# A change to a kernel

A Trainium2 kernel in Tile. Each change is traced through the code before it is run; then its result is given, and at the end why.

## The inputs

From the reference program:

~~~python
D_MODEL = 1024
BATCH = 1
SEQ = 1024
DEPTH = 1
CHUNK = 64
D_MIX = D_MODEL
HEAD_DIM = 64
N_HEADS_A = 8
N_HEADS_B = 8
D_A = N_HEADS_A * HEAD_DIM
D_B = N_HEADS_B * HEAD_DIM
SG_BLOCK = 128
Q_BLOCK = 128
D_FF = 2816
CONV_W = 3
EPS = 1e-6
D_IN = 2 * D_A + 3 * D_B + N_HEADS_B
DEPTH_2 = 2
GRID_W = 64
CTX_LEN = 256
A_HEADS = D_MODEL // (2 * HEAD_DIM)
A_WIDTH = A_HEADS * 2 * HEAD_DIM
A_IN_WIDTH = 4 * A_WIDTH
B_HEADS = D_MODEL // HEAD_DIM
B_KV_HEADS = 4
B_GROUP = B_HEADS // B_KV_HEADS
B_WIDTH = B_HEADS * HEAD_DIM
B_KV_WIDTH = B_KV_HEADS * HEAD_DIM
B_IN_WIDTH = 2 * B_WIDTH + 2 * B_KV_WIDTH
MIX_WIDTH = A_WIDTH
WINDOW = 128
BAND = Q_BLOCK + 2 * WINDOW
ROPE_THETA = 10000.0
NORM_EPS = 1e-6
SUBLN_EPS = 1e-5
NEG_INF = -1e30
ATTN_SCALE = HEAD_DIM ** -0.5
N_A_LAYERS = (DEPTH_2 + 1) // 2
N_B_LAYERS = DEPTH_2 // 2
_drawn_inputs = setup_inputs
def setup_inputs(seed=0):
    out = dict(first_inputs(seed))
    for name, value in second_inputs(seed + 1).items():
        if name != "x":
            out[name + "_2"] = value
    return out
def setup_inputs(seed=0):
    import zlib
    import numpy as np
    out = dict(_drawn_inputs(seed))
    spreads = {}
    factors = {'norm_mix_g': 3.295,
     'sg_ln_g': 7.86,
     'norm_ffn_g': 4.504,
     'b_conv': 4.303,
     'norm_final_g': 2.705,
     'b_mod_2': 4.468,
     'norm_g_2': 5.507,
     'a_lambda_q1_2': 7.545,
     'a_lambda_k1_2': 8.0,
     'a_subln_g_2': 7.719,
     'b_sink_2': 8.0,
     'final_g_2': 2.742}
    for name, (base, spread) in spreads.items():
        noise = np.random.default_rng([zlib.crc32(name.encode()), seed]).standard_normal(out[name].shape)
        drawn = base * np.exp(spread * noise) if base else spread * noise
        out[name] = __import__('jax').numpy.asarray(drawn.astype(out[name].dtype))
    for name, factor in factors.items():
        out[name] = (out[name] * factor).astype(out[name].dtype)
    return out
~~~

## The kernel

This version passes the check below. Parts that the changes do not touch are left out, as marked.

~~~python
from contextlib import ExitStack
import numpy as np
import concourse.bass as bass
import concourse.tile as tile
from concourse import mybir
F32 = mybir.dt.float32
F32R = mybir.dt.float32r
AF = mybir.ActivationFunctionType
ALU = mybir.AluOpType
AX = mybir.AxisListType
PSUM = bass.MemoryType.PSUM
DRAM = bass.MemoryType.DRAM
P = 128
T = 1024
D = 1024
KC = D // P
NB = T // P
CTX = 256
TT = CTX + T
# ... lines 20 to 22 left out
BIG_NEG = -3.0e38
# ... lines 24 to 26 left out
def body(tc, a, stop=None):
    nc = tc.nc
    top = ExitStack()
    with top:
        cp = top.enter_context(tc.tile_pool(name="const", bufs=1))
        ps = top.enter_context(tc.tile_pool(name="ps", bufs=1, space=PSUM))
        dr = top.enter_context(tc.tile_pool(name="dr", bufs=1, space=DRAM))
        prog = Prog(tc, nc, a, cp, ps, dr, stop)
        prog.run()
        prog.xpool.close()
        prog.wstack.close()
def weave(*lists):
    steps = sorted(((i + 0.5) / len(l), j, i) for j, l in enumerate(lists) for i in range(len(l)))
    for _, j, i in steps:
        lists[j][i]()
class Prog:
    def __init__(self, tc, nc, a, cp, ps, dr, stop):
        self.tc, self.nc, self.a, self.cp, self.ps, self.dr, self.stop = tc, nc, a, cp, ps, dr, stop
    def pool(self, name, bufs=1, side=None):
        return self.tc.tile_pool(name=name, bufs=bufs, side=side, reuse_waits="tile")
    def big(self):
        return self.ps.tile([P, 1024], F32, tag="big", name="big", bufs=2)
    def sm(self):
        return self.ps.tile([P, 512], F32, tag="sm", name="sm", bufs=3)
    def acc(self):
        return self.ps.tile([P, 512], F32, tag="acc", name="accp", bufs=1)
# ... lines 53 to 75 stand in the diff
            self.mods.append(self.cp.tile([P, 24, 2], F32, name=f"mod{l}"))
        self.bmod = [self.const(f"b_mod{l}", (P, 24)) for l in range(2)]
# ... lines 78 to 113 stand in the diff
            nc.scalar.copy(hi, tp)
            self.lo(nc.vector, lo, tp, hi)
            return
        t = pool.tile([P, 512], F32, tag="tt", name="tt", bufs=3)
        tv = t[:, 0:w]
        if len(tp.shape) == 3:
            tv = tv.rearrange("p (j q) -> p j q", j=tp.shape[1])
        nc.scalar.copy(tv, tp)
        if mode == 3:
            z = self.zero[:, 0:w]
            if len(tp.shape) == 3:
                z = z.rearrange("p (j q) -> p j q", j=tp.shape[1])
            nc.gpsimd.tensor_tensor(hi, tv, z, ALU.add)
# ... lines 127 to 138 stand in the diff
        out = self.sm()
        for t in range(n):
            self.nc.tensor.matmul(out[:, t:t + 1], acc[:, t * P:(t + 1) * P], self.ones[:, 0:1], start=True, stop=True)
        return out[:, 0:n]
    def rsqrt_tok(self, r, ms, div, eps):
        nc = self.nc
        nc.vector.tensor_scalar(r, ms, 1.0 / div, eps, op0=ALU.mult, op1=ALU.add)
        nc.scalar.activation(r, r, AF.Sqrt)
        nc.vector.reciprocal(r, r)
    def rows(self, pool, r, n):
        tp = self.sm()
        self.nc.tensor.transpose(tp[0:n, 0:P], r, self.ident)
        t = pool.tile([10, P], F32, tag="rows", name="rows", bufs=2)
# ... lines 152 to 156 left out
    def bcast(self, pool, out, r, n):
        t = self.rows(pool, r, n)
        for b0 in range(0, n, 4):
            b1 = min(b0 + 4, n)
            b = self.sm()
            self.spread(b, t, n, b0, b1)
            self.nc.scalar.copy(out[:, b0 * P:b1 * P], b[:, 0:(b1 - b0) * P])
    def dump(self, key):
        if self.stop == key:
            for k in range(KC):
                self.nc.sync.dma_start(self.a["out"][:, k, :], self.X[k])
# ... lines 168 to 177 left out
            return
        self.layer0()
        if self.dump("l0"):
            return
        self.layer1()
        if self.dump("l1"):
            return
        self.final()
    def mix(self):
        nc, a = self.nc, self.a
        self.xpool = ExitStack()
        qd = self.dr.tile([8, 2, 64, T], F32, name="qd")
# ... lines 190 to 201 stand in the diff
                    tp = self.sm()
                    for b in range(4):
                        nc.tensor.transpose(tp[:, b * P:(b + 1) * P], u[:, b0 + b, c * P:(c + 1) * P], self.ident)
# ... lines 205 to 214 stand in the diff
                    box["w"] = self.weights(a["w_out"][n][:, 0:4, :], [P, 4, P])
                wh, wl = box["w"]
                o = self.sm()
                sl = slice(h * 512, (h + 1) * 512)
                for i in range(4):
                    for j, (w, m) in enumerate(((wh, ca[i][0]), (wh, ca[i][1]), (wl, ca[i][0]))):
# ... lines 221 to 227 stand in the diff
                nc.scalar.copy(hi, ob[c])
                self.lo((nc.gpsimd, nc.vector)[c % 2], lo, ob[c], hi)
                cb.append((hi, lo))
            for n in range(KC):
                wh, wl = self.weights(a["w_out"][n][:, 4:8, :], [P, 4, P])
                o = self.big()
                self.gemm2(o, wh, wl, [x[0] for x in cb], [x[1] for x in cb])
                nc.vector.tensor_tensor(self.X[n], o, self.X[n], ALU.add)
    def gemm2(self, o, wh, wl, mh, ml):
        nc = self.nc
        n = len(mh)
        for i in range(n):
            for j, (w, m) in enumerate(((wh, mh[i]), (wh, ml[i]), (wl, mh[i]))):
                for h in (0, 512):
                    nc.tensor.matmul(o[:, h:h + 512], w[:, i, :], m[:, h:h + 512],
                                     start=(i == 0 and j == 0), stop=(i == n - 1 and j == 2))
    def mix_in(self, up, u, qd, kd, vd, cd):
        nc, a = self.nc, self.a
        with ExitStack() as st:
            hp = st.enter_context(self.pool("H"))
            hh = [hp.tile([P, T], F32R, name=f"hh{k}") for k in range(KC)]
            hl = [hp.tile([P, T], F32R, name=f"hl{k}") for k in range(KC)]
            rb = hp.tile([P, T], F32, name="rb")
# ... lines 251 to 277 stand in the diff
                fp = s2.enter_context(self.pool("fp"))
                lng = up.tile([P, 512], F32, name="lng")
                nc.gpsimd.dma_start(lng, a["ln_g"][0:1, :].broadcast_to([P, 512]))
                sgb = up.tile([P, 8], F32, name="sgb")
                nc.gpsimd.dma_start(sgb, a["sg_b"])
                sgh = up.tile([P, 8, P], F32R, name="sgh")
# ... lines 284 to 293 stand in the diff
                    v3 = vt.rearrange("p (h d) -> p h d", h=8)
                    nc.vector.reduce_sum(st_m[:, t, :], v3, axis=AX.X)
                    nc.vector.tensor_scalar(st_m[:, t, :], st_m[:, t, :], -1.0 / 64, None, op0=ALU.mult)
                    c3 = vc.rearrange("p (h d) -> p h d", h=8)
# ... lines 298 to 305 stand in the diff
                    nc.scalar.activation(vf, vf, AF.Sqrt)
                    nc.vector.reciprocal(vf, vf)
                    for t in range(t0, t0 + 4):
                        vc = vcs[t]
# ... lines 310 to 320 stand in the diff
                    v3 = vb.rearrange("p (h d) -> p h d", h=8)
# ... lines 322 to 344 stand in the diff
                    zh = fp.tile([P, T], F32R, tag="zh", name="zh", bufs=1)
                    zl = fp.tile([P, T], F32R, tag="zl", name="zl", bufs=1)
                    z = fp.tile([P, T], F32, tag="z", name="z", bufs=1)
                    nc.vector.tensor_tensor(z, o, rb, ALU.mult)
                    nc.scalar.copy(zh, z)
                    self.lo(nc.vector, zl, z, zh)
                    d = qd if n < 4 else kd
# ... lines 352 to 359 stand in the diff
        nc.gpsimd.dma_start(fb, self.a["f_b"])
        z = fp.tile([8, T], F32, tag="fz", name="fz")
        for h in (0, 1):
            sl = slice(h * 512, (h + 1) * 512)
            nc.scalar.copy(z[:, sl], o[h][32:40, :])
# ... lines 365 to 372 stand in the diff
        nc.vector.tensor_scalar(z, z, fb, 0.0, op0=ALU.add, op1=ALU.min)
        nc.vector.scalar_tensor_tensor(s, w, -1.0, s, op0=ALU.add, op1=ALU.add)
        nc.scalar.activation(c, w, AF.Ln)
        nc.vector.tensor_scalar(w, w, -1.0, 2.0, op0=ALU.mult, op1=ALU.add)
        nc.vector.tensor_tensor(s, s, w, ALU.mult)
        nc.vector.tensor_tensor(c, c, s, ALU.subtract)
        nc.vector.tensor_tensor(c, c, z, ALU.add)
        nc.vector.memset(w, 1.0)
# ... lines 381 to 395 stand in the diff
                v = sp.tile([P, NB, P], F32R, tag="v", name="v")
                bias = sp.tile([P, T], F32, tag="bias", name="bias")
                bd = sp.tile([P, NB, P], F32, tag="bd", name="bd", bufs=1)
                nc.sync.dma_start(q1.bitcast(F32), qd[h].rearrange("a d t -> (a d) t"))
                for x in (0, 64):
                    nc.sync.dma_start(k1[x:x + 64, :].bitcast(F32), kd[h, 0])
                    nc.sync.dma_start(k2[x:x + 64, :].bitcast(F32), kd[h, 1])
                nc.sync.dma_start(v.bitcast(F32), vd[h])
# ... lines 404 to 409 stand in the diff
    def fox_head(self, ap, head, state, obs):
        nc = self.nc
        h, q1, k1, k2, v, bias, bd = head
# ... lines 413 to 419 stand in the diff
                def one(j):
                    if j == 0:
                        box["o"] = self.acc()
                    o = box["o"]
                    x = P if j == nj - 1 else 0
                    for e in range(2):
                        nc.tensor.matmul(o[:, x:256], v[:, j, :], pt[j // 4][e][:, j % 4, x:256],
                                         start=(j == 0 and e == 0), stop=(j == nj - 1 and e == 1))
                def put():
                    o = box["o"]
                    t = ap.tile([64, 256], F32, tag="ot", name="ot")
                    nc.scalar.copy(t, o[64:128, 0:256])
                    r0 = 64 * (h % 2)
                    nc.vector.tensor_tensor(ob[r0:r0 + 64, i2 * 256:(i2 + 1) * 256], o[0:64, 0:256], t, ALU.add)
                return [lambda j=j: one(j) for j in range(nj)] + [put]
            for b in range(2):
                i = 2 * i2 + b
                p, steps = self.fox_rows(ap, i, q1, k1, k2, bias, bd)
                self.fox_slot(ap, state, steps)
                state["tr"] = [lambda j0=j0, p=p, i=i, b=b, pt=pt: self.fox_tr(ap, p, i, b, pt, j0) for j0 in range(0, i + 1, 4)]
                if b == 1:
                    state["next"] = av()
    def fox_slot(self, ap, state, steps):
        last = not steps
        av = state["av"]
# ... lines 445 to 451 stand in the diff
        if state["next"]:
            state["av"], state["next"] = state["next"], []
        if last:
            weave(state["av"])
    def fox_tr(self, ap, p, i, b, pt, j0):
        w = min(4, i + 1 - j0)
        tp = self.sm()
        for j in range(w):
            self.nc.tensor.transpose(tp[:, j * P:(j + 1) * P], p[:, (j0 + j) * P:(j0 + j + 1) * P], self.ident)
        t3 = tp[:, 0:w * P].rearrange("p (j q) -> p j q", j=w)
        dst = (slice(None), slice(0, w), slice(b * P, (b + 1) * P))
        self.split_t(ap, 0, t3, pt[j0 // 4][0][dst], pt[j0 // 4][1][dst], w * P)
    def fox_rows(self, ap, i, q1, k1, k2, bias, bd):
# ... lines 465 to 467 left out
        s = self.big()
# ... lines 469 to 476 left out
        def qk(c0, c1):
            for km, kk in enumerate((k1, k2)):
                nc.tensor.matmul(s[:, off + c0:off + c1], q1[:, i * P:(i + 1) * P], kk[:, c0:c1],
                                 start=(km == 0), stop=(km == 1))
        def soft():
            nc.vector.tensor_tensor_reduce(p[:, m:n], s[:, off + m:off + n], bd[:, i, :], op0=ALU.add, op1=ALU.max,
                                           scale=1.0, scalar=BIG_NEG, accum_out=mx[:, 0:1])
            if m:
                nc.vector.tensor_tensor_reduce(p[:, 0:m], s[:, off:off + m], bias[:, 0:m], op0=ALU.add, op1=ALU.max,
                                               scale=1.0, scalar=BIG_NEG, accum_out=mx[:, 1:2])
# ... lines 487 to 489 left out
            nc.scalar.activation(p[:, 0:n], p[:, 0:n], AF.Exp, bias=nb, scale=0.125, accum_out=r)
# ... lines 491 to 493 left out
        last = steps[-1]
        steps[-1] = lambda: (last(), soft())
        return p, steps
    def ffn(self):
        nc, a = self.nc, self.a
        with ExitStack() as st:
            hp = st.enter_context(self.pool("H2"))
            hh = [hp.tile([P, T], F32R, name=f"fh{k}") for k in range(KC)]
            hl = [hp.tile([P, T], F32R, name=f"fl{k}") for k in range(KC)]
            rb = hp.tile([P, T], F32, name="rb_ffn")
            g = self.cols["g_ffn"]
            with self.pool("sq2") as sq:
                acc = sq.tile([P, T], F32, name="acc2")
                for k in range(KC):
                    nc.scalar.activation(hh[k], self.X[k], AF.Identity, scale=g[:, k:k + 1])
                    nc.vector.scalar_tensor_tensor(hl[k], self.X[k], g[:, k:k + 1], hh[k].bitcast(F32),
                                                   op0=ALU.mult, op1=ALU.subtract)
                    self.sumsq(sq, acc, self.X[k], k, T)
                rt = sq.tile([P, NB], F32, name="rt_ffn")
                self.rsqrt_tok(rt, self.tok_sum(acc, NB), D, 1e-6)
                self.bcast(sq, rb, rt, NB)
            cw = hp.tile([P, 2 * FF_PAIRS, 4], F32, name="cw")
            nc.gpsimd.dma_start(cw, a["conv"])
            wp = st.enter_context(self.pool("wff"))
            yp = st.enter_context(self.pool("yff"))
            steps = self.mod_steps(0, yp)
            def up(n):
                wh, wl = self.weights(a["w_up"][n], [P, KC, P])
                o = self.big()
                self.gemm2(o, wh, wl, hh, hl)
                y = yp.tile([P, T], F32, tag="y", name="y", bufs=2)
                c = yp.tile([P, T], F32, tag="c", name="c", bufs=3)
                nc.vector.tensor_tensor(y, o, rb, ALU.mult)
                nc.scalar.activation(c, y, AF.Identity, scale=cw[:, n, 2:3], bias=cw[:, n, 3:4])
                nc.vector.scalar_tensor_tensor(c[:, 1:], y[:, :-1], cw[:, n, 1:2], c[:, 1:], op0=ALU.mult, op1=ALU.add)
                nc.vector.scalar_tensor_tensor(c[:, 2:], y[:, :-2], cw[:, n, 0:1], c[:, 2:], op0=ALU.mult, op1=ALU.add)
                return c
            def pair(i):
                cg = up(i)
                cv = up(FF_PAIRS + i)
                nc.scalar.activation(cg, cg, AF.Silu)
                nc.vector.tensor_tensor(cv, cg, cv, ALU.mult)
                gh = yp.tile([P, T], F32R, tag="gh", name="gh", bufs=4)
                gl = yp.tile([P, T], F32R, tag="gl", name="gl", bufs=4)
                nc.scalar.copy(gh, cv)
                self.lo(nc.vector, gl, cv, gh)
                return gh, gl
            def down(c0, gs):
                n_ = len(gs)
                for n in range(KC):
                    wh, wl = self.weights(a["w_down"][n][:, c0:c0 + n_, :], [P, n_, P], tag="d", pool=wp)
                    o = self.big()
                    self.gemm2(o, wh, wl, [x[0] for x in gs], [x[1] for x in gs])
                    nc.vector.tensor_tensor(self.X[n], o, self.X[n], ALU.add)
            c0, pend = 0, None
            for gsize in FF_GROUPS:
                gs = []
                for i in range(gsize):
                    gs.append(pair(c0 + i))
                    if c0 + i >= 1:
                        next(steps, None)
                    if i == 0 and pend:
                        down(*pend)
                pend = (c0, gs)
# ... lines 558 to 564 stand in the diff
            acc = [pool.tile([P, D], F32, tag=f"macc{v}", name=f"macc{v}", bufs=1) for v in range(2)]
            for k in range(KC):
                w = pool.tile([P, D], F32, tag="mw", name="mw", bufs=1)
                nc.sync.dma_start(w, self.a["w_mod"][l, k * P:(k + 1) * P, third * D:(third + 1) * D])
                for v in range(2):
                    s = self.cvec[:, v, k:k + 1]
                    if k == 0:
                        nc.vector.tensor_scalar(acc[v], w, s, None, op0=ALU.mult)
                    else:
                        nc.vector.scalar_tensor_tensor(acc[v], w, s, acc[v], op0=ALU.mult, op1=ALU.add)
                if k == KC - 1:
                    o = self.sm()
                    for v in range(2):
                        for n in range(KC):
                            nc.tensor.matmul(o[:, 2 * n + v:2 * n + v + 1], acc[v][:, n * P:(n + 1) * P],
                                             self.ones[:, 0:1], start=True, stop=True)
                    sl = slice(third * KC, (third + 1) * KC)
                    nc.vector.tensor_tensor(self.mods[l][:, sl, :], o[:, 0:16].rearrange("p (n v) -> p n v", v=2),
                                            self.bmod[l][:, sl].unsqueeze(2).broadcast_to([P, KC, 2]), ALU.add)
                yield
    def modulated(self, l, gkey, hh, hl, first):
        nc, a = self.nc, self.a
        mod = self.mods[l]
        with self.pool("mdn") as sq:
            gs = sq.tile([P, 2, KC], F32, name="gs")
            gx = sq.tile([P, KC], F32, name="gx")
            for v in range(2):
                nc.vector.scalar_tensor_tensor(gs[:, v, :], mod[:, KC:2 * KC, v], 1.0, self.cols[gkey],
                                               op0=ALU.add, op1=ALU.mult)
            accc = sq.tile([P, CTX], F32, name="accc")
            if first:
# ... lines 596 to 600 left out
            for k in range(KC):
                if k == 0:
                    nc.scalar.activation(accc, ct[k], AF.Square)
                else:
                    t = sq.tile([P, CTX], F32, tag="sqc", name="sqc", bufs=2)
                    nc.scalar.activation(t, ct[k], AF.Square)
                    nc.vector.tensor_tensor(accc, accc, t, ALU.add)
# ... lines 608 to 611 left out
            rb1 = sq.tile([P, T], F32, name="rb1") if first else None
            rb2 = sq.tile([P, T], F32, name="rb2")
            r2 = sq.tile([P, NB], F32, name="r2")
            if first:
                gf = self.cols["g_fin1"]
                nc.vector.tensor_tensor(gx, gs[:, 0, :], gf, ALU.mult)
                acc1 = sq.tile([P, T], F32, name="acc1")
                acc2 = sq.tile([P, T], F32, name="acc2")
                for k in range(KC):
                    self.sumsq(sq, acc1, self.X[k], k, T)
                    self.sumsq(sq, acc2, self.X[k], k, T, scale=gf[:, k:k + 1])
                r1 = sq.tile([P, NB], F32, name="r1")
                self.rsqrt_tok(r1, self.tok_sum(acc1, NB), D, 1e-6)
                nc.vector.tensor_tensor(r2, r1, r1, ALU.mult)
                nc.vector.tensor_tensor(r2, r2, self.tok_sum(acc2, NB), ALU.mult)
                self.rsqrt_tok(r2, r2, D, 1e-6)
                nc.vector.tensor_tensor(r2, r2, r1, ALU.mult)
            else:
                nc.vector.tensor_copy(gx, gs[:, 0, :])
                acc = sq.tile([P, T], F32, name="acc1")
                for k in range(KC):
                    self.sumsq(sq, acc, self.X[k], k, T)
                self.rsqrt_tok(r2, self.tok_sum(acc, NB), D, 1e-6)
            self.bcast(sq, rb2, r2, NB)
            for k in range(KC):
                for v, src, sc, r, sl, w in ((0, self.X[k], gx[:, k:k + 1], rb2, slice(CTX, TT), T),
                                             (1, ct[k], gs[:, 1, k:k + 1], rbc, slice(0, CTX), CTX)):
                    t = sq.tile([P, w], F32, tag=f"ht{v}", name=f"ht{v}", bufs=2)
                    nc.vector.scalar_tensor_tensor(t, src, sc, r, op0=ALU.mult, op1=ALU.mult)
                    nc.scalar.activation(hh[k][:, sl], t, AF.Identity, bias=mod[:, k, v:v + 1])
                    nc.vector.scalar_tensor_tensor(hl[k][:, sl], t, mod[:, k, v:v + 1], hh[k][:, sl].bitcast(F32),
# ... lines 643 to 648 left out
    def gemm_tt(self, wh, wl, hh, hl, ctx=True):
# ... lines 650 to 660 left out
    def rope_pair(self, pool, wsrc, hh, hl, dst, ctx, cs, sn):
        nc = self.nc
        off = CTX if ctx else 0
        zh, zl, m = [], [], []
        for x in range(2):
            zh.append(pool.tile([P, off + T], F32R, tag="zh", name="zh", bufs=2))
            zl.append(pool.tile([P, off + T], F32R, tag="zl", name="zl", bufs=2))
            wh, wl = self.weights(wsrc[x], [P, KC, P])
# ... lines 669 to 684 left out
    def layer0(self):
# ... lines 686 to 692 left out
        with self.pool("A0") as hp:
            hh = [hp.tile([P, TT], F32R, name=f"ah{k}") for k in range(KC)]
            hl = [hp.tile([P, TT], F32R, name=f"al{k}") for k in range(KC)]
            self.modulated(0, "g_n0", hh, hl, True)
            self.xpool.close()
            with ExitStack() as st:
# ... lines 699 to 718 left out
                for h in range(8):
                    wh, wl = self.weights(a["w_ag"][h], [P, KC, P])
                    o, c = self.gemm_tt(wh, wl, hh, hl)
                    g = zp.tile([P, TT], F32, tag="zh", name="g", bufs=2)
# ... lines 723 to 745 left out
        with ExitStack() as st:
            oh, ol = [], []
            for k in range(KC):
                tag, n = ("stk", 12) if k < 6 else ("p", 6)
                oh.append(ap.tile([P, TT], F32R, tag=tag, name="oh", bufs=n))
                ol.append(ap.tile([P, TT], F32R, tag=tag, name="ol", bufs=n))
# ... lines 752 to 755 left out
            gate = self.mods[0]
            for n in range(KC):
                wh, wl = self.weights(a["w_o"][0, n], [P, KC, P])
# ... lines 759 to 764 left out
    def alloc_x(self, load):
        self.xpool = ExitStack()
        xp = self.xpool.enter_context(self.pool("X2", 1, side="right"))
        self.X = [xp.tile([P, T], F32, name=f"Y{k}") for k in range(KC)]
        self.ctpool = ExitStack()
        cp = self.ctpool.enter_context(self.pool("CT", 1, side="right"))
# ... lines 771 to 774 left out
    def diff(self, sp, ap, o2, q2, k2, v2, g2, lam):
        nc = self.nc
        with ExitStack() as st:
# ... lines 778 to 783 left out
            tail, tr, av, nxt = None, [], [], []
            for h in range(8):
# ... lines 786 to 805 left out
                for qg in range(5):
# ... lines 807 to 809 left out
                    for b in range(2):
# ... lines 811 to 814 left out
                        tr = [lambda j0=j0, p=p, nj=nj, b=b, at=at: self.diff_tr(bp, p, nj, b, at, j0) for j0 in range(0, nj, 4)]
# ... lines 816 to 848 left out
    def diff_tail(self, ap, O, r1, sg, gsrc, dst):
# ... lines 850 to 852 left out
        sq = ap.tile([P, TT], F32, tag="dg", name="dsq", bufs=1)
# ... lines 854 to 862 left out
        for b0, b1 in ((0, 2), (2, 6), (6, 10)):
            o = self.sm()
            w = (b1 - b0) * P
            sl = slice(b0 * P, b1 * P)
# ... lines 867 to 870 left out
    def diff_rows(self, ap, i, n, maps, zero, lam, r1):
# ... lines 872 to 876 left out
        def qk(m, e):
            q, ka, kb = maps[m]
            c0, c1 = parts[e]
# ... lines 880 to 890 left out
            nc.vector.tensor_tensor_reduce(ps[m][:, c0:c1], s[:, off:off + w], zero[:, 0:w], op0=ALU.add, op1=ALU.max,
                                           scale=1.0, scalar=BIG_NEG, accum_out=mx[:, e:e + 1])
# ... lines 893 to 906 left out
    def layer1(self):
# ... lines 908 to 912 left out
        with self.pool("B0") as hp:
            hh = [hp.tile([P, TT], F32R, name=f"bh{k}") for k in range(KC)]
            hl = [hp.tile([P, TT], F32R, name=f"bl{k}") for k in range(KC)]
            self.modulated(1, "g_n1", hh, hl, False)
            with ExitStack() as st:
# ... lines 918 to 933 left out
                for h in range(8):
                    wh, wl = self.weights(a["w_bg"][h], [P, KC, P])
                    o, _ = self.gemm_tt(wh, wl, hh, hl, False)
# ... lines 937 to 947 left out
        with ExitStack() as st:
            cat = st.enter_context(self.pool("cat3"))
# ... lines 950 to 954 left out
            gate = self.mods[1]
            for n in range(KC):
                wh, wl = self.weights(a["w_o"][1, n], [P, KC, P])
# ... lines 958 to 963 left out
    def window(self, O, q3, k3, v3, g3):
        nc = self.nc
        with ExitStack() as st:
            sp = st.enter_context(self.pool("wstk"))
# ... lines 968 to 976 left out
            pend = []
# ... lines 978 to 996 left out
    def win_rows(self, ap, i, kv, qs, ka, kb, wm, wm0, sink, nsink):
        nc = self.nc
        hs = slice(4 * kv, 4 * kv + 4)
# ... lines 1000 to 1008 left out
        def qk(g):
# ... lines 1010 to 1016 left out
            nc.vector.tensor_tensor_reduce(p, s[:, 256:256 + n], mask, op0=ALU.add, op1=ALU.max,
                                           scale=1.0, scalar=BIG_NEG, accum_out=mx[:, g:g + 1])
# ... lines 1019 to 1030 left out
    def win_out(self, ap, i, kv, pl, jb, v, O, g3):
        nc = self.nc
        box = {}
        def tr(j):
# ... lines 1035 to 1037 left out
            hi = ap.tile([P, 512], F32R, tag="ph", name="ph", bufs=7)
            lo = ap.tile([P, 512], F32R, tag="pl", name="pl", bufs=7)
# ... lines 1040 to 1070 left out
    def final(self):
        nc = self.nc
        with self.pool("fin") as sq:
            acc = sq.tile([P, T], F32, name="accf")
# ... lines 1075 to 1163 left out
~~~

## The check

Each version is built for the chip and then run in the instruction-level simulator with its race detector on. The run must end, and the outputs must be finite and agree with the reference within bounds. A version can fail by a data race, a semaphore race, a deadlock, NaN or inf, wrong values, a read of memory that it has not written, or a refusal by the build. The simulator fills memory that was never written with NaN and refuses most reads of bytes that still belong to an earlier tile. Tile gives a tile its slot at its first write; tiles of one tag take their slots in the order in which the code first writes them, while other ready work may be reordered; a deadlock over slots is found when the kernel is built. The race detector takes semaphore waits and drains, with what follows from them, as order. Queue order serves between TensorE's matmuls and transposes, except in the row-tile case below; on another engine it does not order a compute instruction's write after an earlier compute instruction's read, whatever the distance. It also counts as data races, when nothing orders them, two engines on one PSUM bank and 32-partition quadrant, reads included; two matmuls from different row tiles of one tiling mode into one bank and quadrant; and two Pool instructions in which different Q7 cores both read or both write the same 16 partitions, the cores being counted from each operand's start partition. A wait on an engine's compute instruction covers its earlier compute instructions. Most reads of SBUF or PSUM bytes last written under another tensor's name are refused, padding included.

## Change 1, to the kernel above

~~~diff
--- before.py
+++ after.py
@@ -53,23 +53,24 @@
     def open_w(self):
         self.wstack = ExitStack()
         self.wpool = self.wstack.enter_context(self.pool("W"))
-    def const(self, key, shape, dtype=F32):
+    def const(self, key, shape, dtype=F32, eng=None):
         t = self.cp.tile(list(shape), dtype, name="c_" + key)
-        self.nc.sync.dma_start(t, self.a[key])
+        (eng or self.nc.sync).dma_start(t, self.a[key])
         return t
     def lo(self, eng, out, src, hi):
         eng.tensor_tensor(out, src, hi.bitcast(F32), ALU.subtract)
     def setup(self):
         nc = self.nc
-        self.ident = self.const("ident", (P, P))
+        self.cols = {}
+        self.cols["g_mix"] = self.const("g_mix", (P, KC), eng=nc.sync)
         self.ones = self.cp.tile([P, P], F32, name="ones")
         nc.vector.memset(self.ones, 1.0)
-        self.ones_r = self.cp.tile([P, P], F32R, name="ones_r")
-        nc.vector.tensor_copy(self.ones_r, self.ones)
+    def setup2(self):
+        nc = self.nc
+        self.ident = self.const("ident", (P, P))
         self.erow = self.cp.tile([10, 10, P], F32, name="erow")
         nc.vector.tensor_copy(self.erow, self.ident[0:10, 0:10].unsqueeze(2).broadcast_to([10, 10, P]))
-        self.cols = {}
-        for key in ("g_mix", "g_ffn", "g_fin1", "g_n0", "g_n1", "g_fin2"):
+        for key in ("g_ffn", "g_fin1", "g_n0", "g_n1", "g_fin2"):
             self.cols[key] = self.const(key, (P, KC))
         self.mods = []
         for l in range(2):
@@ -78,36 +79,44 @@
         self.cvec = self.cp.tile([P, 2, KC], F32, name="cvec")
         nc.sync.dma_start(self.cvec, self.a["cvec"])
         nc.scalar.activation(self.cvec, self.cvec, AF.Silu)
-    def weights(self, src, shape, tag="w", raw_bufs=2, bufs=2, pool=None, q=None):
+    def weights(self, src, shape, tag="w", raw_bufs=2, bufs=2, pool=None, tags=None):
         nc = self.nc
         pool = pool or self.wpool
-        raw = pool.tile(shape, F32, tag=tag + "r", name=tag + "r", bufs=raw_bufs)
-        (q or nc.sync).dma_start(raw, src)
-        hi = pool.tile(shape, F32R, tag=tag + "h", name=tag + "h", bufs=bufs)
-        lo = pool.tile(shape, F32R, tag=tag + "l", name=tag + "l", bufs=bufs)
+        tr, th, tl = tags or (tag + "r", tag + "h", tag + "l")
+        raw = pool.tile(shape, F32, tag=tr, name="wr", bufs=raw_bufs)
+        nc.sync.dma_start(raw, src)
+        hi = pool.tile(shape, F32R, tag=th, name="wh", bufs=bufs)
+        lo = pool.tile(shape, F32R, tag=tl, name="wl", bufs=bufs)
         nc.scalar.copy(hi, raw)
         self.lo(nc.gpsimd, lo, raw, hi)
         return hi, lo
-    def gemm_tok(self, hh, hl, src, nt, width, evac):
-        nc = self.nc
+    def tok_banks(self, t0, n, width):
+        ts = list(range(t0, t0 + n))
+        if t0 % 8 == 0:
+            bg = [self.big() for _ in range((n + 1) // 2)]
+            outs = [bg[i // 2][:, 512 * (i % 2):512 * (i % 2) + width] for i in range(n)]
+        else:
+            outs = [(self.sm() if i < 3 else self.acc())[:, 0:width] for i in range(n)]
+        return ts, outs
+    def tok_step(self, bank, w, hh, hl, kk):
+        wh, wl = w
+        for t, o in zip(*bank):
+            sl = slice(t * P, (t + 1) * P)
+            for e in range(2):
+                k = 2 * kk + e
+                self.nc.tensor.matmul(o, hh[k][:, sl], wh[:, e, :], start=(k == 0), stop=False)
+                self.nc.tensor.matmul(o, hh[k][:, sl], wl[:, e, :], start=False, stop=False)
+                self.nc.tensor.matmul(o, hl[k][:, sl], wh[:, e, :], start=False, stop=(k == KC - 1))
+    def gemm_tok(self, hh, hl, src, nt, width, evac, first=None):
         for t0 in range(0, nt, 4):
-            ts = list(range(t0, min(t0 + 4, nt)))
-            if t0 % 8 == 0:
-                bg = [self.big() for _ in range((len(ts) + 1) // 2)]
-                outs = [bg[i // 2][:, 512 * (i % 2):512 * (i % 2) + width] for i in range(len(ts))]
+            if t0 or first is None:
+                bank = self.tok_banks(t0, min(4, nt - t0), width)
+                for kk in range(KC // 2):
+                    self.tok_step(bank, self.weights(src(kk), [P, 2, width]), hh, hl, kk)
             else:
-                outs = [(self.sm() if i < 3 else self.acc())[:, 0:width] for i in range(len(ts))]
-            for kk in range(KC // 2):
-                wh, wl = self.weights(src(kk), [P, 2, width])
-                for i, t in enumerate(ts):
-                    sl = slice(t * P, (t + 1) * P)
-                    for e in range(2):
-                        k = 2 * kk + e
-                        nc.tensor.matmul(outs[i], hh[k][:, sl], wh[:, e, :], start=(k == 0), stop=False)
-                        nc.tensor.matmul(outs[i], hh[k][:, sl], wl[:, e, :], start=False, stop=False)
-                        nc.tensor.matmul(outs[i], hl[k][:, sl], wh[:, e, :], start=False, stop=(k == KC - 1))
-            for i, t in enumerate(ts):
-                evac(t, outs[i])
+                bank = first
+            for t, o in zip(*bank):
+                evac(t, o)
     def split_t(self, pool, mode, tp, hi, lo, w):
         nc = self.nc
         if mode == 0:
@@ -127,12 +136,12 @@
         else:
             nc.scalar.copy(hi, tv)
         self.lo(nc.gpsimd, lo, tv, hi)
-    def sumsq(self, pool, acc, chunk, k, w, scale=None):
+    def sumsq(self, pool, acc, chunk, k, w, scale=None, tag="sq"):
         nc = self.nc
         if k == 0:
             self.nc.scalar.activation(acc, chunk, AF.Square, **({} if scale is None else {"scale": scale}))
             return
-        sq = pool.tile([P, w], F32, tag="sq", name="sq", bufs=2)
+        sq = pool.tile([P, w], F32, tag=tag, name="sq", bufs=2)
         nc.scalar.activation(sq, chunk, AF.Square, **({} if scale is None else {"scale": scale}))
         nc.vector.tensor_tensor(acc, acc, sq, ALU.add)
     def tok_sum(self, acc, n):
@@ -190,12 +199,16 @@
         kd = self.dr.tile([8, 2, 64, T], F32, name="kd")
         vd = self.dr.tile([8, P, NB, P], F32, name="vd")
         cd = self.dr.tile([8, T], F32, name="cd")
+        fsa = ExitStack()
+        fa = fsa.enter_context(self.pool("fstk0"))
         uvp = ExitStack()
-        up = uvp.enter_context(self.pool("uv", 1, side="right"))
+        up = uvp.enter_context(self.pool("uv"))
         u = up.tile([P, NB, 512], F32, name="u")
         self.mix_in(up, u, qd, kd, vd, cd)
         with ExitStack() as st:
-            cat = st.enter_context(self.pool("cat"))
+            xp = self.xpool.enter_context(self.pool("X", 1, side="right"))
+            self.X = [xp.tile([P, T], F32, name=f"X{k}") for k in range(KC)]
+            cat = st.enter_context(self.pool("cat", 1, side="right"))
             ca = [[cat.tile([P, T], F32R, tag=f"ca{e}", name=f"ca{e}", bufs=4) for e in range(2)] for _ in range(4)]
             for c in range(4):
                 for b0 in (0, 4):
@@ -205,10 +218,6 @@
                     sl = slice(b0 * P, b0 * P + 512)
                     self.split_t(None, 0, tp, ca[c][0][:, sl], ca[c][1][:, sl], 512)
             uvp.close()
-            xp = self.xpool.enter_context(self.pool("X", 1, side="right"))
-            self.X = [xp.tile([P, T], F32, name=f"X{k}") for k in range(KC)]
-            for k in range(KC):
-                nc.sync.dma_start(self.X[k], a["xT"][:, k, :])
             ob = [cat.tile([P, T], F32, name=f"ob{c}") for c in range(4)]
             def part(n, h, box={}):
                 if h == 0:
@@ -221,7 +230,8 @@
                         nc.tensor.matmul(o, w[:, i, :], m[:, sl], start=(i == 0 and j == 0), stop=(i == 3 and j == 2))
                 nc.vector.tensor_tensor(self.X[n][:, sl], o, self.X[n][:, sl], ALU.add)
             fill = [lambda n=n, h=h: part(n, h) for n in range(KC) for h in range(2)]
-            self.fox(ob, fill, qd, kd, vd, cd)
+            self.fox(fa, ob, fill, qd, kd, vd, cd)
+            fsa.close()
             cb = []
             for c in range(4):
                 hi, lo = [cat.tile([P, T], F32R, tag=f"ca{e}", name=f"cb{e}", bufs=4) for e in range(2)]
@@ -251,27 +261,46 @@
             rt = hp.tile([P, NB], F32, name="rt")
             wf = hp.tile([P, KC, P], F32R, name="wf")
             g = self.cols["g_mix"]
-            fo = [self.sm() for _ in range(2)]
+            bank0 = self.tok_banks(0, 4, 512)
             with self.pool("sqp") as sq:
-                xs = [sq.tile([P, T], F32, tag="x", name="x", bufs=8) for _ in range(KC)]
+                xs = [sq.tile([P, T], F32, tag="x", name="x", bufs=6) for _ in range(KC)]
+                acc = sq.tile([P, T], F32, name="acc")
+                ws = {}
+                def load_w(kk):
+                    ws[kk] = self.weights(a["w_uv"][2, kk], [P, 2, 512])
+                def conv(k):
+                    nc.scalar.activation(hh[k], xs[k], AF.Identity, scale=g[:, k:k + 1])
+                    nc.vector.scalar_tensor_tensor(hl[k], xs[k], g[:, k:k + 1], hh[k].bitcast(F32),
+                                                   op0=ALU.mult, op1=ALU.subtract)
+                nc.sync.dma_start(xs[0], a["xT"][:, 0, :])
+                load_w(0)
+                nc.sync.dma_start(xs[1], a["xT"][:, 1, :])
+                conv(0)
+                conv(1)
+                for kk in range(KC // 2):
+                    if kk:
+                        load_w(kk)
+                    for k in (2 * kk + 2, 2 * kk + 3):
+                        if k < KC:
+                            nc.sync.dma_start(xs[k], a["xT"][:, k, :])
+                            conv(k)
+                    if kk == 0:
+                        wfr = sq.tile([P, KC, 8], F32, name="wfr")
+                        nc.sync.dma_start(wfr, a["w_f"])
+                        nc.gpsimd.memset(wf.bitcast(F32), 0.0)
+                        nc.gpsimd.tensor_copy(wf[:, :, 0:8], wfr)
+                        self.lo(nc.gpsimd, wf[:, :, 32:40], wfr, wf[:, :, 0:8])
+                    for k in (2 * kk, 2 * kk + 1):
+                        self.sumsq(sq, acc, xs[k], k, T)
+                    self.tok_step(bank0, ws[kk], hh, hl, kk)
+                    if kk == 0:
+                        self.setup2()
+                fo = [self.sm() for _ in range(2)]
                 for k in range(KC):
-                    nc.sync.dma_start(xs[k], a["xT"][:, k, :])
-                wfr = sq.tile([P, KC, 8], F32, name="wfr")
-                nc.gpsimd.dma_start(wfr, a["w_f"])
-                nc.gpsimd.memset(wf.bitcast(F32), 0.0)
-                nc.gpsimd.tensor_copy(wf[:, :, 0:8], wfr)
-                self.lo(nc.gpsimd, wf[:, :, 32:40], wfr, wf[:, :, 0:8])
-                acc = sq.tile([P, T], F32, name="acc")
-                for k in range(KC):
-                    x = xs[k]
-                    nc.scalar.activation(hh[k], x, AF.Identity, scale=g[:, k:k + 1])
-                    nc.vector.scalar_tensor_tensor(hl[k], x, g[:, k:k + 1], hh[k].bitcast(F32),
-                                                   op0=ALU.mult, op1=ALU.subtract)
                     for j, m in enumerate((hh[k], hl[k])):
                         for h in (0, 1):
                             nc.tensor.matmul(fo[h], wf[:, k, :], m[:, h * 512:(h + 1) * 512],
                                              start=(k == 0 and j == 0), stop=(k == KC - 1 and j == 1))
-                    self.sumsq(sq, acc, x, k, T)
                 self.rsqrt_tok(rt, self.tok_sum(acc, NB), D, 1e-6)
                 self.bcast(sq, rb, rt, NB)
             with ExitStack() as s2:
@@ -284,10 +313,14 @@
                 sgl = up.tile([P, 8, P], F32R, name="sgl")
                 st_m = up.tile([P, NB, 8], F32, name="st_m")
                 st_v = up.tile([P, NB, 8], F32, name="st_v")
-                vnh = up.tile([P, NB, 512], F32R, name="vnh")
-                vnl = up.tile([P, NB, 512], F32R, name="vnl")
+                vnh = up.tile([P, 4, 512], F32R, name="vnh")
+                vnl = up.tile([P, 4, 512], F32R, name="vnl")
                 vcs = {}
+                def put_u(t, o):
+                    nc.scalar.activation(u[:, t, :], o, AF.Gelu, scale=rt[:, t:t + 1])
                 def put_v(t, o):
+                    if t == 4:
+                        ln_v(0)
                     vt = fp.tile([P, 512], F32, tag="vb", name="vt", bufs=2)
                     vc = vcs[t] = fp.tile([P, 512], F32, tag="vc", name="vc", bufs=4)
                     nc.scalar.activation(vt, o, AF.Gelu, scale=rt[:, t:t + 1])
@@ -298,8 +331,6 @@
                     nc.vector.tensor_tensor(c3, v3, st_m[:, t, :].unsqueeze(2).broadcast_to([P, 8, 64]), ALU.add)
                     nc.scalar.activation(vt, vc, AF.Square)
                     nc.vector.reduce_sum(st_v[:, t, :], v3, axis=AX.X)
-                    if t % 4 == 3:
-                        ln_v(t - 3)
                 def ln_v(t0):
                     vf = st_v[:, t0:t0 + 4, :].rearrange("p a b -> p (a b)")
                     nc.vector.tensor_scalar(vf, vf, 1.0 / 64, 1e-6, op0=ALU.mult, op1=ALU.add)
@@ -310,11 +341,20 @@
                         c3 = vc.rearrange("p (h d) -> p h d", h=8)
                         nc.vector.tensor_tensor(c3, c3, st_v[:, t, :].unsqueeze(2).broadcast_to([P, 8, 64]), ALU.mult)
                         nc.gpsimd.tensor_tensor(vc, vc, lng, ALU.mult)
-                        nc.scalar.copy(vnh[:, t, :], vc)
-                        self.lo(nc.vector, vnl[:, t, :], vc, vnh[:, t, :])
-                def put_u(t, o):
-                    nc.scalar.activation(u[:, t, :], o, AF.Gelu, scale=rt[:, t:t + 1])
+                        nc.scalar.copy(vnh[:, t - t0, :], vc)
+                        self.lo(nc.vector, vnl[:, t - t0, :], vc, vnh[:, t - t0, :])
+                    for h in range(8):
+                        hs = slice(h * 64, (h + 1) * 64)
+                        o = self.sm()[:, 0:256]
+                        nc.tensor.matmul(o, sgh[:, h, :], vnh[:, :, hs], start=True, stop=False)
+                        nc.tensor.matmul(o, sgh[:, h, :], vnl[:, :, hs], start=False, stop=False)
+                        nc.tensor.matmul(o, sgl[:, h, :], vnh[:, :, hs], start=False, stop=True)
+                        uh = u[:, t0:t0 + 4, hs]
+                        nc.vector.scalar_tensor_tensor(uh, o.rearrange("p (b d) -> p b d", b=4), sgb[:, h:h + 1], uh,
+                                                       op0=ALU.add, op1=ALU.mult)
                 def put_vb(t, o):
+                    if t == 0:
+                        ln_v(4)
                     vb = fp.tile([P, 512], F32, tag="vb", name="vb", bufs=2)
                     nc.scalar.activation(vb, o, AF.Identity, scale=rt[:, t:t + 1])
                     vhl = fp.tile([P, 8, P], F32R, tag="vhl", name="vhl", bufs=1)
@@ -322,23 +362,16 @@
                     nc.scalar.copy(vhl[:, :, 0:64], v3)
                     self.lo(nc.vector, vhl[:, :, 64:128], v3, vhl[:, :, 0:64])
                     nc.sync.dma_start(vd[:, :, t, :].rearrange("h p e -> p h e"), vhl.bitcast(F32))
-                def gate(h):
-                    hs = slice(h * 64, (h + 1) * 64)
-                    o = self.sm()
-                    nc.tensor.matmul(o, sgh[:, h, :], vnh[:, :, hs], start=True, stop=False)
-                    nc.tensor.matmul(o, sgh[:, h, :], vnl[:, :, hs], start=False, stop=False)
-                    nc.tensor.matmul(o, sgl[:, h, :], vnh[:, :, hs], start=False, stop=True)
-                    nc.vector.scalar_tensor_tensor(u[:, :, hs], o.rearrange("p (b d) -> p b d", b=NB), sgb[:, h:h + 1],
-                                                   u[:, :, hs], op0=ALU.add, op1=ALU.mult)
-                self.gemm_tok(hh, hl, lambda kk: a["w_uv"][1, kk], NB, 512, put_v)
+                self.gemm_tok(hh, hl, lambda kk: a["w_uv"][2, kk], NB, 512, put_u, bank0)
                 self.forget(fp, fo, rb, cd)
-                self.gemm_tok(hh, hl, lambda kk: a["w_uv"][2, kk], NB, 512, put_u)
                 sgr = fp.tile([P, 8, P], F32, tag="fz", name="sgr")
                 nc.gpsimd.dma_start(sgr, a["sg_wT"])
                 nc.gpsimd.memset(sgr[64:128, :, 0:64], 0.0)
                 nc.scalar.copy(sgh, sgr)
                 self.lo(nc.gpsimd, sgl, sgr, sgh)
-                for n in range(KC):
+                self.gemm_tok(hh, hl, lambda kk: a["w_uv"][1, kk], NB, 512, put_v)
+                self.gemm_tok(hh, hl, lambda kk: a["w_uv"][0, kk], NB, 512, put_vb)
+                for n in (0, 4, 1, 5, 2, 6, 3, 7):
                     wh, wl = self.weights(a["w_qk"][n], [P, KC, P])
                     o = self.big()
                     self.gemm2(o, wh, wl, hh, hl)
@@ -352,8 +385,6 @@
                     c = 2 * (n % 4)
                     nc.sync.dma_start(d[c:c + 2, 0], zh.bitcast(F32))
                     nc.sync.dma_start(d[c:c + 2, 1], zl.bitcast(F32))
-                    gate(n)
-                self.gemm_tok(hh, hl, lambda kk: a["w_uv"][0, kk], NB, 512, put_vb)
     def forget(self, fp, o, rb, cd):
         nc = self.nc
         fb = fp.tile([8, 1], F32, name="fb")
@@ -365,8 +396,8 @@
             nc.vector.tensor_tensor(z[:, sl], o[h][0:8, :], z[:, sl], ALU.add)
         nc.vector.tensor_tensor(z, z, rb[0:8, :], ALU.mult)
         s = fp.tile([8, T], F32, tag="z", name="fs")
-        w = fp.tile([8, T], F32, name="fw")
-        c = fp.tile([8, T], F32, name="fc")
+        w = fp.tile([8, T], F32, tag="zh", name="fw")
+        c = fp.tile([8, T], F32, tag="zl", name="fc")
         nc.scalar.activation(s, z, AF.Abs, bias=fb)
         nc.scalar.activation(s, s, AF.Sigmoid, scale=-1.0)
         nc.vector.tensor_scalar(w, s, -1.0, 1.0, op0=ALU.mult, op1=ALU.add)
@@ -381,15 +412,16 @@
         nc.vector.tensor_tensor_scan(s, w, c, 0.0, op0=ALU.mult, op1=ALU.add)
         nc.vector.tensor_scalar(s, s, -8.0, None, op0=ALU.mult)
         nc.sync.dma_start(cd, s)
-    def fox(self, obs, fill, qd, kd, vd, cd):
+    def fox(self, fa, obs, fill, qd, kd, vd, cd):
         nc = self.nc
         with ExitStack() as st:
-            sp = st.enter_context(self.pool("fstk", bufs=2))
+            fb = st.enter_context(self.pool("fstk1"))
             ap = st.enter_context(self.pool("fatt", bufs=2))
             mask = ap.tile([P, P], F32, name="cmask", bufs=1)
             nc.gpsimd.dma_start(mask, self.a["cmask"])
             heads, state = [], {"tr": [], "av": [], "next": [], "fill": fill, "n": 0}
             for h in range(8):
+                sp = (fa, fb)[h % 2]
                 q1 = sp.tile([P, T], F32R, tag="q1", name="q1")
                 k1 = sp.tile([P, T], F32R, tag="k1", name="k1")
                 k2 = sp.tile([P, T], F32R, tag="k2", name="k2")
@@ -404,6 +436,9 @@
                 nc.sync.dma_start(bias, cd[h:h + 1, :].broadcast_to([P, T]))
                 nc.gpsimd.tensor_tensor(bd, bias.rearrange("p (b s) -> p b s", b=NB),
                                         mask.unsqueeze(1).broadcast_to([P, NB, P]), ALU.add)
+                if h == 1:
+                    for k in range(KC):
+                        nc.sync.dma_start(self.X[k], self.a["xT"][:, k, :])
                 heads.append((h, q1, k1, k2, v, bias, bd))
                 self.fox_head(ap, heads[-1], state, obs)
             self.fox_slot(ap, state, [])
@@ -413,7 +448,7 @@
         ob = obs[h // 2]
         for i2 in range(NB // 2):
             nj = 2 * i2 + 2
-            pt = [[ap.tile([P, 4, 2 * P], F32R, tag=f"pt{e}", name=f"pt{e}", bufs=4) for e in range(2)]
+            pt = [[ap.tile([P, 4, 2 * P], F32R, tag=f"pt{e}", name=f"pt{e}", bufs=3) for e in range(2)]
                   for _ in range((nj + 3) // 4)]
             def av(nj=nj, pt=pt, i2=i2):
                 box = {}
@@ -445,7 +480,7 @@
         state["av"] = []
         state["n"] += 1
         fill = []
-        if state["fill"] and (state["n"] % 3 == 2 or last):
+        if state["fill"] and (state["n"] % 3 == 2 and state["n"] > 6 or last):
             fill = [state["fill"].pop(0)] if not last else state["fill"]
         weave(steps, state["tr"], av, fill)
         state["tr"] = []
@@ -558,7 +593,29 @@
                 c0 += gsize
             for _ in steps:
                 pass
-            down(*pend)
+            c0, gs = pend
+            ws = []
+            for n0 in (0, 4):
+                ws.append(self.weights(a["w_down"][n0:n0 + 4, :, c0:c0 + 2, :].rearrange("n p c m -> p n c m"), [P, 4, 2, P]))
+            accs = [yp.tile([P, T], F32, tag="c", name=f"acc{v}", bufs=3) for v in range(2)]
+            gf = self.cols["g_fin1"]
+            for h in range(2):
+                sl = slice(h * 512, (h + 1) * 512)
+                for n in range(KC):
+                    wh, wl = [w[:, n % 4] for w in ws[n // 4]]
+                    if n % 2 == 0:
+                        big = self.big()
+                    o = big[:, 512 * (n % 2):512 * (n % 2) + 512]
+                    for i, (gh, gl) in enumerate(gs):
+                        for j, (w, m) in enumerate(((wh, gh), (wh, gl), (wl, gh))):
+                            nc.tensor.matmul(o, w[:, i, :], m[:, sl], start=(i == 0 and j == 0),
+                                             stop=(i == len(gs) - 1 and j == 2))
+                    x = self.X[n][:, sl]
+                    nc.vector.tensor_tensor(x, o, x, ALU.add)
+                    for v in range(2):
+                        self.sumsq(yp, accs[v][:, sl], x, n, 512, scale=gf[:, n:n + 1] if v else None, tag="y")
+                if h == 0:
+                    self.accs = accs
     def mod_steps(self, l, pool):
         nc = self.nc
         for third in range(3):
~~~

### Trace

1. Hunks in order:
- `setup` keeps `g_mix` and `ones`. `ident`, `erow`, the other `cols`, `mods` and `cvec` move to `setup2`; `ones_r` goes.
- `weights` takes explicit tags. `gemm_tok` splits into `tok_banks` and `tok_step`. `sumsq` takes a tag.
- `mix`: pool `fstk0` opens early, `uv` goes to the default side, `X` opens on the right, and the `X` load leaves `mix`.
- `mix_in`: `bank0` fills both `big` slots, `x` has 6 buffers, and `fo` is taken later.
- `vnh`/`vnl` hold 4 blocks, the gates move into `ln_v`, and the order becomes u, v, vb, qk.
- `forget`: `fw`, `fc` take tags `zh`, `zl`.
- `fox`: even heads use `fa`, odd heads `fb`. `X` is loaded at `h == 1`, `pt` has 3 buffers, and fill needs `n > 6`.
- `ffn`: the last down projection goes through 512-column halves and accumulates squares.

2. `setup2` and its consumers. The first uses of `ident` and `erow` in this part are in `rows` and `spread`, reached through `self.bcast(sq, rb, rt, NB)`. `self.setup2()` runs at `kk == 0`, before that. `conv` needs only `g_mix`, which `setup` loads. `tok_sum` needs `ones`, memset in `setup`. Whether an omitted line uses `ones_r` cannot be seen.

3. `xs` rotation. `xs[6]` takes the slot of `xs[0]`. The readers of `xs[0]` are `conv(0)` and the `sumsq` at `kk == 0`, while `xs[6]` is loaded at `kk == 2`. Likewise `xs[7]` follows `xs[1]`. The accumulator starts at k=0 and runs k=1..7 in order, and every read precedes its slot's reuse.

4. Space in `mix_in`, bytes per partition.
- const: 512+512+5120+192+384+192+64 = 6976.
- W: 6×4096 = 24576.
- `fstk0`: 6×4096 = 24576.
- `uv`: 16384+2048+32+4096+4096+8192+8192+256+256 = 43552.
- H: 65536+4096+32+4096 = 73760.
- `sqp`: 24576+4096+8192+256+1024 = 38144.

The sum is 211584, against the Trainium skill's SBUF figure of about 208 KiB usable, 212992. It fits by about 1,200 on the printed tiles.

5. PSUM slots in `gemm_tok` with `bank0`. Does t0=4 wait for ever on `fo`? It takes three `sm` and `acc`, while `fo` holds two of the three `sm` slots. The readers of `fo` are `nc.scalar.copy(z[:, sl], o[h][32:40, :])` and the vector add in `forget`. They need only `fo` and a fresh `fz` slot, not the t0=4 results. Other ready work may be moved ahead, so they can free the slots.

6. `ln_v(0)` inside `put_v(4)`. The slots for t=4,5,6 fill `sm`, and the first gate tile needs the t=4 slot. Its reader is the Gelu of `put_v(4)`, written after the gates. That Gelu needs a `vb` slot from t=2, whose readers do not wait on a gate. The later `vc` slots are released by the `lo` operations of `ln_v(0)`, which precede the gates. No cycle closes. Shapes: `vnh[:, :, hs]` is 4×64 = 256 columns, matching `o[:, 0:256]` and `b=4`. `u` is complete before the gates, because `put_u` now runs first. `ln_v(4)` overwrites `vnh` only after the gates of `ln_v(0)` read it, a dependency Tile tracks.

7. `forget` tags. `fw` and `fc` have 8 partitions in `zh`/`zl` slots of [128, T]. The qk loop rewrites those tags afterwards, and slot release orders it. `for n in (0, 4, 1, 5, ...)` covers each n once, with `d` and `c` computed from n.

8. Who writes `self.X[n]` before `part` reads it? The removed block was `for k in range(KC): nc.sync.dma_start(self.X[k], ...)`, emitted before `fox`. It is replaced by the load under `if h == 1:`, emitted after `fox_head` for h=0 has returned. The reader is `nc.vector.tensor_tensor(self.X[n][:, sl], o, self.X[n][:, sl], ALU.add)`. Can a fill run in head 0?

9. Counting slots. `"n": 0` at the start, and `state["n"] += 1` precedes the test. `fox_head` loops `for i2 in range(NB // 2)` = 4 and `for b in range(2)`, with one `fox_slot` each, so 8 calls per head.
- Head 0, call 1: n=1, no fill.
- Call 5: n=5, 5%3 = 2 but 5 > 6 is false, no fill.
- Call 8 (i=7): n=8, 8%3 = 2 and 8 > 6, so `fill = [state["fill"].pop(0)]`.

`weave(steps, state["tr"], av, fill)` executes it at once. The popped entry is `part(0, 0)`.

10. What it reads. `part(0, 0)` loads `w_out[0]`, multiplies with `ca`, and adds `X[0][:, 0:512]` in place. No earlier printed line writes `X[0]`: `mix` only creates the tiles, and the load comes with h=1, whose calls start at n=9. Could reordering bring the load first? The add is traced earlier and both reads and writes `X[0]`, so the later DMA is ordered behind it. The next fill, at n=11, follows the load and is sound, but the first is not. The bytes are unwritten, or left by an earlier tile, whichever place the pool gets. The later DMA would also erase the n=0 contribution of that half, a second consequence.

11. `ca` itself is written by the `split_t` loop before `fox`, so the other operand of `part(0, 0)` is valid. `fa.tile` for h=2 reuses the head 0 slots, and Tile waits for head 0's readers. `pt` with 3 buffers: a row pair takes at most 2 tiles of each `e`. The two tiles of the next pair can need one still held by the pending `av`, whose matmuls need only their own `pt` and `acc`, so no cycle shows.

12. `ffn` tail. `accs` take `c` slots and `sumsq` starts each half at n=0, so no unwritten accumulator is read. `FF_GROUPS` is left out, so the length of the last group cannot be checked against `c0 + 2`.

13. Weighing. Steps 2 to 7 close on printed lines. Step 10 holds on every schedule, since dependency order puts the add before the load. The uninitialised read of `X[0]` is met in `fox`, ahead of any output comparison; the lost contribution would only show later. The forecast is a refused read of unwritten memory at the first fill.

Verdict before the run: it reads memory that it has not written, or goes out of bounds (chance of passing: 4 in 100).

### Result

The version read memory that it had not written, or went out of bounds.

~~~text
RuntimeError: Attempt to read data for sbuf tensor X0_1780 (id: 224) accessed memory that's potentially conflicting with
  - zh_1767 (line 378, 
~~~

## Trying a fix

Steps 8 to 10 found it: the refused `X0_1780` is the `self.X[0]` that `part(0, 0)` adds to at n=8, while its bytes still belong to `zh_1767` of `mix_in`. The message is cut after line 378. Fills must start after head 0; moving the threshold keeps the late load.

~~~diff
--- before.py
+++ after.py
@@ -481,5 +481,5 @@
         state["n"] += 1
         fill = []
-        if state["fill"] and (state["n"] % 3 == 2 and state["n"] > 6 or last):
+        if state["fill"] and (state["n"] % 3 == 2 and state["n"] > 8 or last):
             fill = [state["fill"].pop(0)] if not last else state["fill"]
         weave(steps, state["tr"], av, fill)
~~~

The first fill now comes at n=11, traced after the loads under `h == 1`, so every add finds its `X[n]` loaded and no load erases a sum. The 16 fills end at n=56, inside the 64 row calls. No tile or byte is added. The risk left is a second fault after `fox`, mainly in the `ffn` tail, where the last group's length, likely 2, rests on a left-out line. Chance of passing: 87 in 100.

The patched version passed the check.

The run confirms that with the first fill at n=11 the refused read is gone and that no second fault shows under this check; the patched version was not run on a chip. The patch cures the order and keeps the late load. It gives up the one fill in head 0. Moving the load to `if h == 0:` would also trace it before that fill, but was not run. The other hunks passed only together.

## Why change 1 failed

An in-place add needs its load traced ahead of it: Tile orders two accesses to the same bytes, at least one of them a write, as the code writes them, so a DMA traced after the add cannot be moved before it. The order follows from `if h == 1:` in `fox` and the counter in `fox_slot`. Before the change, `mix` issued the load of every `self.X[k]` ahead of `fox`, so a fill at any count found its chunk loaded.

A chip would be harmed: the add would take stale bytes, and the later DMA, ordered behind it, would overwrite the sum. The first four chunks' contribution to `X0` columns 0 to 511 would be lost. This follows from the code; not run.

The trace in hindsight. The forecast was right, and steps 8 to 10 decided it. The recounts hold: 8 calls per head, 211584 printed bytes against about 208 KiB, next fill at n = 11. One overstatement, in step 13: "Steps 2 to 7 close on printed lines". Step 2 left `ones_r` open on omitted lines, and the sum of step 4 covers printed tiles only. Step 12 rested on the omitted `FF_GROUPS`. Step 10 left open whether the bytes were unwritten or another tile's; the message settles it as another tile's. The patched version keeps the other hunks, and its pass settles, for this check, the doubts on `ones_r`, space, the slot waits of steps 5, 6 and 11, and the last group's length.

To carry over. When a load of an in-place accumulator moves into a loop whose body runs deferred fill work by a counter, count the calls made before the load is traced and check that none of them pops a reader.
